# A change to a kernel

A Trainium2 kernel in Tile. Each change is traced through the code before it is run; then its result is given, and at the end why.

## The inputs

From the reference program:

~~~python
D_MODEL = 1024
BATCH = 1
SEQ = 2048
DEPTH = 1
DEC_BATCH = 8
DEC_SEQ = 4
PAST_LEN = 2048
PAGE_SIZE = 128
ATT_HEAD_DIM = 64
ATT_HEADS = (D_MODEL // 2) // ATT_HEAD_DIM
ATT_KV_HEADS = ATT_HEADS // 4
ATT_GROUP = ATT_HEADS // ATT_KV_HEADS
ATT_WIDTH = ATT_HEADS * ATT_HEAD_DIM
WINDOW = 128
NUM_BUCKETS = 32
MAX_DISTANCE = 128
HG_KEY = 128
HG_VAL = 128
HG_HEADS = (D_MODEL // 2) // HG_VAL
HG_WIDTH = HG_HEADS * HG_VAL
HG_FDIM = HG_HEADS * HG_KEY
HG_CHUNK = 64
MIX_WIDTH = ATT_WIDTH + HG_WIDTH
D_FF = ((8 * D_MODEL // 3 + 127) // 128) * 128
CONV_W = 3
RMS_EPS = 1e-6
SPLITS = (ATT_WIDTH, ATT_KV_HEADS * ATT_HEAD_DIM, ATT_KV_HEADS * ATT_HEAD_DIM,
          HG_FDIM, HG_FDIM, HG_WIDTH, HG_WIDTH)
PROJ_WIDTH = sum(SPLITS)
SPLIT_IDX = [sum(SPLITS[:i + 1]) for i in range(len(SPLITS) - 1)]
kernel_name = 'hymba_swa_sink_hgrn2_convffn_step'
_first_inputs = setup_inputs
_narrow_inputs = setup_inputs
~~~

The reference program's inputs, by name, type and shape:

~~~text
x_prompt: float32 [1, 2048, 1024]
x_sample: float32 [8, 4, 1024]
cache_k_win: float32 [1, 8, 128, 2, 64]
cache_v_win: float32 [1, 8, 128, 2, 64]
state_hgrn: float32 [1, 8, 4, 128, 128]
state_conv: float32 [1, 8, 2, 2816]
norm1_g: float32 [1, 1024]
w_in: float32 [1, 1024, 2816]
attn_sinks: float32 [1, 8]
rel_bias: float32 [32, 8]
lb_gamma: float32 [2, 512]
attn_out_g: float32 [1, 512]
hg_out_g: float32 [1, 512]
w_out: float32 [1, 1024, 1024]
norm2_g: float32 [1, 1024]
w_ffn_in: float32 [1, 1024, 5632]
conv_w: float32 [1, 3, 2816]
conv_b: float32 [1, 2816]
w_ffn_out: float32 [1, 2816, 1024]
final_g: float32 [1024]
~~~

## The kernel

This version passes the check below. Parts that the changes do not touch are left out, as marked.

~~~python
from contextlib import ExitStack
import numpy as np
import concourse.bass as bass
import concourse.tile as tile
from concourse import mybir
from concourse._compat import with_exitstack
F32 = mybir.dt.float32
F32R = mybir.dt.float32r
I32 = mybir.dt.int32
U8 = mybir.dt.uint8
BF16 = mybir.dt.bfloat16
AF = mybir.ActivationFunctionType
ALU = mybir.AluOpType
AX = mybir.AxisListType
P = 128
SEQ = 2048
NS = 32
KT = 8
NH = 4
DFF = 2816
NFF = DFF // P
EPS = 1e-6
NEG = -1.0e30
LEVELS = (64, 32, 16, 8, 4, 2)
GROUPS = (2,) * 11
A_ORDER = (6, 7, 8, 9, 10, 11, 12, 13, 0, 1, 2, 3, 4, 5, 14, 15, 16, 17, 18, 19, 20, 21)
MIX_ORDER = (4, 5, 0, 1, 2, 3, 6, 7)
F_ORDER = []
# ... lines 29 to 32 left out
F_LAST = [(f"w_fo{NFF // 2 - 1}", _v, 512) for _v in range(4)]
XTRA = 544
TQ = [512, 512, 512, 544]
BLK = [[(0, 512)]] * 3 + [[(0, 272), (272, 272)]]
V_N1, V_N2, V_NF, V_AG, V_HG, V_LB, V_CW, V_CB, V_SK, V_SR = 0, 8, 16, 24, 28, 32, 40, 106, 128, 136
V_N = 137
C_ID, C_M1 = 0, 128
C_N = 144
ENG = {mybir.EngineType.PE, mybir.EngineType.DVE, mybir.EngineType.Activation}
@with_exitstack
def hybrid_step(ctx, tc, ins, outs):
    nc = tc.nc
    clk = {"pe": 0.0, "act": 0.0, "dve": 0.0}
# ... lines 46 to 48 left out
    HOP = 0.15
    def note(eng, cost, outs, srcs):
        t = clk[eng]
        for n in srcs:
            w = wrote.get(n)
            if w:
                t = max(t, w[0] + HOP * (w[1] != eng))
        for n in outs:
            for w in (wrote.get(n), used.get(n)):
                if w:
                    t = max(t, w[0] + HOP * (w[1] != eng))
        clk[eng] = t = t + cost
        for n in srcs:
            used[n] = (t, eng)
        for n in outs:
            wrote[n] = (t, eng)
        latest[0] = max(latest[0], t)
    def names(*aps):
        return [a.tensor.name for a in aps if hasattr(a, "tensor")]
    def width_of(a):
        return int(np.prod(a.shape[1:]))
    def act(out, in_, func, **kw):
        nc.scalar.activation(out, in_, func, **kw)
        kind = {AF.Exp: "e", AF.Ln: "e", AF.Sigmoid: "s", AF.Silu: "u"}.get(func, table[0])
        note("act", 0.093 + width_of(out) / 1200 + 1.28 * (kind != table[0]),
             names(out, kw.get("accum_out")), names(in_, kw.get("bias"), kw.get("scale")))
        table[0] = kind
    def log_exp_tables():
        nc.scalar.preload_act_table_set("natural_log_exp_and_others")
        note("act", 1.28, [], [])
        table[0] = "e"
    class Vector:
        def __getattr__(self, op):
            def issue(*args, **kw):
                getattr(nc.vector, op)(*args, **kw)
                out = kw.pop("out", args[0] if args else None)
                srcs = names(*args, *kw.values())
                note("dve", 0.065 + width_of(out) / 960, names(out, kw.get("accum_out")), srcs)
            return issue
    dve = Vector()
    def mm(out, lhsT, rhs, start, stop):
        nc.tensor.matmul(out, lhsT=lhsT, rhs=rhs, start=start, stop=stop)
        n = width_of(out)
        note("pe", n / 2400 if lhsT.dtype == F32R else max(0.214, n / 600), names(out), names(lhsT, rhs))
    def tr(out, in_, identity):
        nc.tensor.transpose(out, in_, identity)
        note("pe", 0.107, names(out), names(in_))
    def dma(dst, src):
        nc.sync.dma_start(dst, src)
        for n in names(dst):
            wrote[n] = (max(clk["pe"], used.get(n, (0.0,))[0]) + 3.5, "dma")
    cst = ctx.enter_context(tc.tile_pool(name="cst", bufs=1))
    wp = ctx.enter_context(tc.tile_pool(name="wp", bufs=2))
    xp = ctx.enter_context(tc.tile_pool(name="xp", bufs=1))
    sp = ctx.enter_context(tc.tile_pool(name="sp", bufs=1))
    pg = ctx.enter_context(tc.tile_pool(name="pg", bufs=1, space=bass.MemoryType.PSUM))
    pm = ctx.enter_context(tc.tile_pool(name="pm", bufs=1, space=bass.MemoryType.PSUM))
    dp = ctx.enter_context(tc.tile_pool(name="dp", bufs=1, space=bass.MemoryType.DRAM))
    NX, NA, NB, NL = 50, 8, 7, 5
    NRAW, NPAIR = 2, 3
    def xx(shape, name, dt=F32):
        return xp.tile(shape, dt, tag="xx", name=name, bufs=NX)
    def ta(shape, name, dt=F32):
        return xp.tile(shape, dt, tag="ta", name=name, bufs=NA)
    def tb(shape, name, dt=F32):
        return xp.tile(shape, dt, tag="tb", name=name, bufs=NB)
    def ld(shape, name, dt=F32):
        return xp.tile(shape, dt, tag="ld", name=name, bufs=NL)
    def gbank(shape, name):
        return pg.tile(shape, F32, tag="g", name=name, bufs=2)
    def sbank(shape, name):
        return mbank(shape, name)
    def obank(shape, name):
        return pm.tile(shape, F32, tag="o", name=name, bufs=2)
    def mbank(shape, name):
        return pm.tile(shape, F32, tag="m", name=name, bufs=4)
    ctx.enter_context(tc.manual_schedule(engines=ENG))
    def small(shape, name, bufs=4):
        return sp.tile(shape, F32, tag="s_" + name, name=name, bufs=bufs)
    def hilo(src, hi, lo):
        act(hi, src, AF.Copy)
        dve.tensor_tensor(out=lo, in0=src, in1=hi.bitcast(F32), op=ALU.subtract)
    order = []
    for half in range(2):
        for q in (2 * half, 2 * half + 1):
            order += [("w_in", u, 1024) for u in A_ORDER]
        first = [("w_fi", u, 1024) for u in range(4)]
        order += [("w_out", u, 1024) for u in range(KT)] + first[:2]
        order += [("w_out", u, 1024) for u in range(KT)] + first[2:] + first
        order += F_ORDER + F_LAST * (1 + half)
    wtiles = {}
    raws = {}
    wnext = {"load": 0, "split": 0, "take": 0, "done": 0}
    def load_weights(upto):
        while wnext["load"] < min(upto, wnext["split"] - len(halves) + NRAW, len(order)):
            i = wnext["load"]
            name, u, n = order[i]
            raws[i] = wp.tile([P, 1024], F32, tag="raw", name=f"wr{i}", bufs=NRAW)
            dma(raws[i][:, :n], ins[name][u])
            wnext["load"] += 1
    def split_lo():
        while halves:
            _, raw, hi, lo = halves.pop(0)
            dve.tensor_tensor(out=lo, in0=raw, in1=hi.bitcast(F32), op=ALU.subtract)
    def prefetch(upto):
        load_weights(len(order))
        while wnext["split"] < min(upto, wnext["done"] + NPAIR, len(order)):
            i = wnext["split"]
            n = order[i][2]
            if i not in raws:
                split_lo()
                load_weights(len(order))
            hi = wp.tile([P, 1024], F32R, tag="hl", name=f"wh{i}", bufs=2 * NPAIR)
            lo = wp.tile([P, 1024], F32R, tag="hl", name=f"wl{i}", bufs=2 * NPAIR)
            raw = raws.pop(i)
            act(hi[:, :n], raw[:, :n], AF.Copy)
            halves.append((i, raw[:, :n], hi[:, :n], lo[:, :n]))
            wtiles[i] = (hi, lo)
            wnext["split"] += 1
        load_weights(len(order))
    halves = []
    def take(name, u, width, first=True):
        i = wnext["take"]
        assert order[i][:2] == (name, u), (order[i], name, u)
        if first:
            wnext["done"] = i
        prefetch(i + 1)
        if any(j <= i for j, *_ in halves):
            split_lo()
        wnext["take"] += 1
        n = order[i][2]
        return tuple(t[:, :n].rearrange("p (k f) -> p k f", f=width) for t in wtiles.pop(i))
    def done():
        wnext["done"] = wnext["take"]
    def gemm(out, terms):
        n = 3 * len(terms)
        i = 0
        for wh, wl, xh, xl in terms:
            for a, b in ((wh, xh), (wh, xl), (wl, xh)):
                mm(out, lhsT=a, rhs=b, start=(i == 0), stop=(i == n - 1))
                i += 1
                if i % 4 == 0:
                    poll()
                if 2 * i == n:
                    split_lo()
    lanes = {"n": [], "a": [], "h": []}
    width = {"n": 1, "a": 1, "h": 3}
    AHEAD, BACKLOG = 0.0, 3.0
    def lay(lane, gen):
        lanes[lane].append([gen, 0.0])
        return lanes[lane][-1]
    def advance(lane, entry):
        latest[0] = 0.0
        if next(entry[0], "end") == "end":
            lanes[lane].remove(entry)
        entry[1] = latest[0]
    def poll():
        for lane in lanes:
            for entry in lanes[lane][:width[lane]]:
                now = clk["pe"]
                if entry[1] <= now + AHEAD and max(clk["dve"], clk["act"]) <= now + BACKLOG:
                    advance(lane, entry)
    def tick():
        split_lo()
        prefetch(wnext["take"] + 2)
        poll()
    def work(done, *first):
        split_lo()
        n = 0
        while not done():
            n += 1
            best = min((entry[1] + 2.0 * (lane not in first), i, lane) for lane in lanes
                       for i, entry in enumerate(lanes[lane][:width[lane]]))
            advance(best[2], lanes[best[2]][best[1]])
        if n > 1:
            drained.append((first, n))
    def drain(*names):
        work(lambda: not any(lanes[x] for x in names), *names)
    def apart(gen):
        entry = lay("n", gen)
        work(lambda: entry not in lanes["n"], "n")
    drained = []
    vec = cst.tile([P, V_N], F32, tag="vec", name="vec")
    dma(vec, ins["vec"])
    con = cst.tile([P, C_N], F32, tag="con", name="con")
    dma(con, ins["con"])
    ident = con[:, C_ID:C_ID + P]
    reset = cst.tile([P, XTRA], BF16, tag="reset", name="reset")
# ... lines 237 to 239 left out
    ones = cst.tile([P, P], F32, tag="ones", name="ones")
    nc.gpsimd.memset(ones, 1.0)
    epsc = cst.tile([P, 1], F32, tag="epsc", name="epsc")
    nc.gpsimd.memset(epsc, EPS)
    def rms_rstd(acc, q, dim, name, pcs=None):
        r = tb([P, TQ[q]], f"rs_{name}")
        for o, n in (BLK[q] if pcs is None else pcs):
            ps = mbank([P, n], f"ss_{name}")
            mm(ps, lhsT=ones, rhs=acc[:, o:o + n], start=True, stop=True)
            act(r[:, o:o + n], ps, AF.Ln, scale=1.0 / dim, bias=epsc)
            act(r[:, o:o + n], r[:, o:o + n], AF.Exp, scale=-0.5)
        return r
    def add_square(acc, x, name):
        t = (xx if acc is None and name not in ("an", "n1 ") else tb)([P, x.shape[1]], f"sq_{name.strip()}")
        act(t, x, AF.Square)
        if acc is None:
            return [t]
        sum_squares(acc)
        acc.append(t)
        return acc
    def sum_squares(acc):
        if len(acc) > 1:
            t = acc.pop()
            dve.tensor_tensor(out=acc[0], in0=acc[0], in1=t, op=ALU.add)
        return acc[0]
    accs = {}
    def squares(q, key, get, n, per=2, name=None):
        acc = None
        for k in range(n):
            acc = add_square(acc, get(k), name or key)
            if k % per == per - 1 and k < n - 1:
                yield
            accs[key, q] = acc
        sum_squares(acc)
        yield
    def norm_hilo(q, key, get, n, goff, dim, dst, per=2, inplace=False):
        r = rms_rstd(sum_squares(accs.pop((key, q))), q, dim, f"{key}{q}")
        yield
        pend = None
        for k in range(n + 1):
# ... lines 280 to 286 left out
            if pend is not None:
                h0, hi0 = pend
                lo = xx([P, TQ[q]], f"lo_{key}{q}_{k - 1}_", F32R)
                dve.tensor_tensor(out=lo, in0=h0, in1=hi0.bitcast(F32), op=ALU.subtract)
                dst[0].append(hi0)
                dst[1].append(lo)
            pend = (h, hi)
            if k % per == per - 1 and k < n - 1:
                yield
    xn = {}
    xraw = {}
    def load_x(q, k, alloc=ld):
        t = alloc([P, TQ[q]], f"xr{q}_{k}_")
        dma(t, ins[f"x{q}"][:, k, :])
        return t
    def norm1_sum(q):
        if q == 0:
            xraw[0] = [load_x(q, k, xx) for k in range(KT)]
            return squares(q, "n1", xraw[0].__getitem__, KT)
        return squares(q, "n1", lambda k: load_x(q, k), KT, name="n1 " if q == 2 else "n1")
    def norm1(q):
        xn[q] = ([], [])
        get = xraw[q].__getitem__ if q == 0 else lambda k: load_x(q, k)
        return norm_hilo(q, "n1", get, KT, V_N1, 1024, xn[q], inplace=True)
    log_exp_tables()
    lay("n", norm1_sum(0))
    drain("n")
    prefetch(2)
    split_lo()
    lay("n", norm1(0))
    drain("n")
    xraw.clear()
    lmask = cst.tile([P, 64 * 7], U8, tag="lmask", name="lmask")
    dma(lmask, ins["lmask"])
    one_b = xx([32, 392], "one_b")
    dma(one_b, ins["one_b"])
    msk_b = xx([8, 384], "msk_b")
    dma(msk_b, ins["msk_b"])
    anti = xx([P, P], "anti")
    dma(anti, ins["anti"])
    scr = dp.tile([8, 384], F32, tag="scr", name="scr")
    bias = []
    def build_bias():
        rps = mbank([8, 384], "rps")
        mm(rps, lhsT=one_b[:, 384:392], rhs=one_b[:, :384], start=True, stop=True)
        rsb = xx([8, 384], "rsb")
        dve.tensor_tensor(out=rsb, in0=rps, in1=msk_b, op=ALU.add)
        dma(scr, rsb)
        hks = []
        for h2 in range(4):
            hk = xx([P, 2, 256], "hk")
            s0 = scr[0:1, 0:256]
            dma(hk, bass.AP(tensor=s0.tensor, offset=s0.offset + 2 * h2 * 384,
                                          ap=[[1, P], [384, 2], [1, 256]]))
            hks.append(hk)
        yield
        yield
        for h2 in range(4):
# ... lines 345 to 347 left out
            bt = cst.tile([P, 2, 256], F32, tag=f"bias{h2}", name=f"bias{h2}")
# ... lines 349 to 374 left out
    lbt = cst.tile([P, 3, NH], F32, tag="lbt", name="lbt")
    g0, g1 = vec[:, V_LB:V_LB + 4], vec[:, V_LB + 4:V_LB + 8]
    lm = xx([P, 4], "lm")
# ... lines 378 to 390 left out
    ctail = cst.tile([P, NFF, 2], F32, tag="ctail", name="ctail")
# ... lines 392 to 399 left out
    def prod(q, name, u, w, src, pname):
        xh, xl = src
        for o, n in BLK[q]:
            ps = gbank([P, n], pname)
            gemm(ps, [(w[0][:, k, :], w[1][:, k, :], xh[k][:, o:o + n], xl[k][:, o:o + n]) for k in range(KT)])
            yield o, n, ps
    def att_proj(q):
        T = TQ[q]
# ... lines 408 to 410 left out
        st["kraw"] = sp.tile([P, P + NS], F32, tag="kraw", name="kraw", bufs=1) if q == 3 else None
        for u in range(6):
            if u == 2:
                drain("a")
                qo = st["qo"] = xp.tile([P, 4, T], F32, tag="qo", name=f"qo{q}", bufs=1)
# ... lines 416 to 431 left out
    def attention(q, st):
# ... lines 433 to 435 left out
        def pad_v(src):
            vtp = mbank([P, P], "vtp")
            tr(vtp, src, ident)
            v = xx([P, 8, 64], "vpad", F32R)
            nc.gpsimd.memset(v.bitcast(F32), 0.0)
            src = vtp.rearrange("p (a d) -> p a d", a=2)
            act(v[:, 0:4:3, :], src, AF.Copy)
            dve.tensor_tensor(out=v[:, 4:8:3, :], in0=src, in1=v[:, 0:4:3, :].bitcast(F32), op=ALU.subtract)
            return v
# ... lines 445 to 449 left out
        def split_q(j):
            qh, ql = tb([P, 4, P], "qh", F32R), tb([P, 4, P], "ql", F32R)
            hilo(qo[:, :, j * P:(j + 1) * P], qh, ql)
            qhl[j] = (qh, ql)
# ... lines 454 to 456 left out
        def scores(j, kv):
            has = not (q == 0 and j == 0)
            nk = 256 if has else P
            if j == 0:
                kc = kj if has else (kh[:, 0:P], kl[:, 0:P])
            else:
                kc = (kh[:, (j - 1) * P:(j + 1) * P], kl[:, (j - 1) * P:(j + 1) * P])
            vb = [vlast if j == 0 else vp[j - 1], vp[j]] if has else [vp[j]]
            qh, ql = qhl[j]
            r = slice(64 * kv, 64 * kv + 64)
            mx = small([P, 4], "mx", 2)
            ngm = small([P, 4], "ngm", 2)
            den = small([P, 4], "den", 2)
            es = small([P, 4], "es", 2)
            sink = vec[:, V_SK + 4 * kv:V_SK + 4 * kv + 4]
            pt = []
            for hp in range(2):
                sps_ = sbank([P, 2, nk], "sps")
                for c2 in range(2):
                    c = 2 * hp + c2
                    for i, (a, b) in enumerate(((qh, kc[0]), (qh, kc[1]), (ql, kc[0]))):
                        mm(sps_[:, c2, :], lhsT=a[r, c, :], rhs=b[r, :],
                                         start=(i == 0), stop=(i == 2))
                p_ = ta([P, 2, nk], "pp")
                h0 = 4 * kv + 2 * hp
                for c2 in range(2):
                    c = 2 * hp + c2
                    dve.tensor_tensor_reduce(out=p_[:, c2, :], in0=sps_[:, c2, :],
                                             in1=bias[h0 // 2][:, c2, 256 - nk:256], scale=1.0,
                                             scalar=sink[:, c:c + 1], op0=ALU.add, op1=ALU.max,
                                             accum_out=mx[:, c:c + 1])
                pt.append(p_)
            dve.tensor_scalar(out=ngm, in0=mx, scalar1=-1.0, scalar2=None, op0=ALU.mult)
            dve.tensor_tensor(out=es, in0=sink, in1=mx, op=ALU.subtract)
            act(es, es, AF.Exp)
            for c in range(4):
                act(pt[c // 2][:, c % 2, :], pt[c // 2][:, c % 2, :], AF.Exp, bias=ngm[:, c:c + 1],
                    accum_out=den[:, c:c + 1])
            return j, kv, pt, vb, nk, den, es
        def scale(u):
            j, kv, pt, vb, nk, den, es = u
            dve.tensor_tensor(out=den, in0=den, in1=es, op=ALU.add)
            dve.reciprocal(den, den)
            for c in range(4):
                dve.tensor_scalar(out=pt[c // 2][:, c % 2, :], in0=pt[c // 2][:, c % 2, :],
                                  scalar1=den[:, c:c + 1], scalar2=None, op0=ALU.mult)
            return j, kv, pt, vb, nk
        opsd = {}
        def flip(u, kb):
            j, kv, pt, vb, nk = u
            tp = mbank([P, 4, P], "tp")
            for c in range(4):
                tr(tp[:, c, :], pt[c // 2][:, c % 2, kb * P:(kb + 1) * P], ident)
            th = tb([P, 4, P], "th", F32R)
            tl = tb([P, 4, P], "tl", F32R)
            act(th, tp, AF.Copy)
            dve.tensor_tensor(out=tl, in0=tp, in1=th.bitcast(F32), op=ALU.subtract)
            return u, kb, th, tl
        def values(f):
            (j, kv, pt, vb, nk), kb, th, tl = f
            last = nk // P - 1
            if kv == 0 and kb == 0:
                opsd[j] = obank([P, 4, P], "ops")
            ops = opsd[j].rearrange("p a d -> p (a d)")
            vf = vb[kb].rearrange("p a d -> p (a d)")
            vh, vl = vf[:, P * kv:P * kv + P], vf[:, 256 + P * kv:256 + P * kv + P]
            for i, (a, b) in enumerate(((vh, th), (vh, tl), (vl, th))):
                mm(ops, lhsT=a, rhs=b.rearrange("p a d -> p (a d)"),
                                 start=(kv == 0 and kb == 0 and i == 0), stop=(kv == 1 and kb == last and i == 2))
            if kv == 1 and kb == last:
                act(qo[:, :, j * P:(j + 1) * P], opsd.pop(j), AF.Copy)
        prev = None
        pend = None
        for j in range(4):
            for kv in range(2):
                if pend is not None:
                    values(pend)
                if prev is not None:
                    pend = flip(prev, 0)
                cur = scores(j, kv)
                yield
                if pend is not None:
                    values(pend)
                    pend = flip(prev, 1) if prev[4] > P else None
                prev = scale(cur)
                if kv == 1 and j < 3:
                    split_q(j + 1)
                    vp.append(pad_v(vt[:, (j + 1) * P:(j + 2) * P]))
                yield
        values(pend)
        pend = flip(prev, 0)
        if q < 3:
            kprev[0] = tuple(sp.tile([P, 256], F32R, tag="kj", name=f"kj{q}", bufs=2) for _ in range(2))
            for t, s in zip(kprev[0], (kh, kl)):
                dve.tensor_copy(t[:, 0:P], s[:, 384:512].bitcast(F32))
            vprev[0] = sp.tile([P, P], F32, tag="vlast", name="vlast", bufs=1)
            dve.tensor_copy(vprev[0], vt[:, 384:512])
        yield
        values(pend)
        pend = flip(prev, 1)
        yield
        values(pend)
        yield
        if q == 3:
# ... lines 561 to 577 left out
    def attention_sample(qo, kraw, vt, bias_s):
# ... lines 579 to 602 left out
        for z in range(2):
            sps_ = sbank([P, 160], "spss")
            for b in range(4):
                lq = qbd[:, 4 * z + b].rearrange("p t v c -> p (t v c)")
                mm(sps_[32 * b:32 * b + 32, 0:P], lhsT=lq, rhs=ck[z][:, b, :], start=True, stop=True)
                mm(sps_[32 * b:32 * b + 32, P:160], lhsT=lq, rhs=kraw[:, P:P + NS], start=True, stop=True)
            p_ = xx([P, 160], "pps")
            mx, ngm, es, den = (small([P, 1], n, 2) for n in ("mxs", "ngms", "ess", "dens"))
            dve.tensor_tensor_reduce(out=p_, in0=sps_, in1=bias_s[:, z, :], scale=1.0, scalar=sink,
                                     op0=ALU.add, op1=ALU.max, accum_out=mx)
            dve.tensor_scalar(out=ngm, in0=mx, scalar1=-1.0, scalar2=None, op0=ALU.mult)
            dve.tensor_tensor(out=es, in0=sink, in1=mx, op=ALU.subtract)
            act(es, es, AF.Exp)
            act(p_, p_, AF.Exp, bias=ngm, accum_out=den)
            ps_.append((p_, es, den))
        yield
        for p_, es, den in ps_:
            dve.tensor_tensor(out=den, in0=den, in1=es, op=ALU.add)
            dve.reciprocal(den, den)
            dve.tensor_scalar(out=p_, in0=p_, scalar1=den, scalar2=None, op0=ALU.mult)
        yield
        pts = []
        for p_, es, den in ps_:
            t1 = mbank([P, 2, P], "t1")
            tr(t1[:, 0, :], p_[:, 0:P], ident)
            tr(t1[0:NS, 1, :], p_[:, P:160], ident)
            s1 = xx([P, 2, P], "s1")
            act(s1[:, 0, :], t1[:, 0, :], AF.Copy)
            dve.tensor_copy(s1[0:NS, 1, :], t1[0:NS, 1, :])
            pts.append(s1)
        yield
        ops = obank([P, 8, 4, 2, 4], "opss")
        for z in range(2):
            for b in range(4):
                o_ = ops[:, 4 * z + b].rearrange("p t v c -> p (t v c)")
                mm(o_, lhsT=cv[z][:, b, :], rhs=pts[z][:, 0, 32 * b:32 * b + 32], start=True, stop=False)
                mm(o_, lhsT=vs, rhs=pts[z][0:NS, 1, 32 * b:32 * b + 32], start=False, stop=True)
        for kv in range(2):
            r = slice(64 * kv, 64 * kv + 64)
            for c in range(4):
                dve.tensor_copy(qo[r, c, 512:544].rearrange("p (b t) -> p b t", t=4), ops[r, :, :, kv, c])
    def val_proj(q):
        xh, xl = xn[q]
        vh = [xx([P, 512], f"vh{q}{j}") for j in range(4)]
        if q == 3:
            vh.append(xx([NS, 512], "vhs"))
        for g in range(2):
            ws = [take("w_in", 6 + 2 * g + kh, 256, kh == 0) for kh in range(2)]
            for j, v in enumerate(vh):
                m = P if j < 4 else NS
                c = slice(j * P, j * P + m)
                ps = gbank([m, 256], "gv")
                gemm(ps, [(xh[k][:, c], xl[k][:, c], ws[k // 4][0][:, k % 4, :], ws[k // 4][1][:, k % 4, :])
                          for k in range(KT)])
                act(v[:, 256 * g:256 * g + 256], ps, AF.Copy)
                if j == len(vh) - 1:
                    done()
# ... lines 660 to 662 left out
    def bview(t, b, w=512):
        return t[:, :w].rearrange("p (n two b) -> p n two b", two=2, b=b)
    def head_proj(q, h):
        work(lambda: len(lanes["h"]) <= 2, "h")
        T = TQ[q]
        sg = xx([P, T], "sg")
# ... lines 669 to 683 left out
        tick()
    def gated(q, h, get):
        key = (q, 4 + h)
        t = (tb if key in mixt else xx)([P, TQ[q]], f"mix{q}_{4 + h}")
        get(t)
        if key in mixt:
            dve.tensor_tensor(out=mixt[key], in0=mixt[key], in1=t, op=ALU.mult)
            ready.add(key)
        else:
            mixt[key] = t
    def gate_proj(q, h):
        w = take("w_in", 18 + h, P)
        def get(g):
            for o, n, ps in prod(q, "w_in", 0, w, xn[q], "gg"):
                act(g[:, o:o + n], ps, AF.Sigmoid)
                dve.scalar_tensor_tensor(out=g[:, o:o + n], in0=ps, scalar=vec[:, V_HG + h:V_HG + h + 1],
                                         in1=g[:, o:o + n], op0=ALU.mult, op1=ALU.mult)
        gated(q, h, get)
        log_exp_tables()
        done()
        tick()
    def hgrn(q, h, sg, qs):
        T = TQ[q]
        vh = vhs[q]
        lbc, oml, nml = lbt[:, 0, h:h + 1], lbt[:, 1, h:h + 1], lbt[:, 2, h:h + 1]
        cb = xx([P, T], "cb")
        act(cb, sg, AF.Ln, scale=oml, bias=lbc)
        yield
        dve.tensor_tensor_scan(out=cb, data0=reset[:, :T], data1=cb, initial=0.0, op0=ALU.mult, op1=ALU.add)
        qf = tb([P, T // 2], "qf")
        dve.tensor_scalar(out=qf, in0=sg[:, 1:T:2], scalar1=oml, scalar2=lbc, op0=ALU.mult, op1=ALU.add)
        dve.tensor_tensor(out=qf, in0=qf, in1=qs[:, 1:T:2], op=ALU.mult)
        kk = sg
        dve.tensor_scalar(out=kk, in0=sg, scalar1=nml, scalar2=oml, op0=ALU.mult, op1=ALU.add)
        qfs = None
        if q == 3:
            qfs = small([P, 16], "qfs", 2)
            dve.tensor_copy(qfs, qf[:, 256:272])
        A = xx([P, 4, P], "amat")
        nc.gpsimd.memset(A, 0.0)
        yield
        lev = {}
        def level(b):
            e = ta([P, 512], "lev")
            ev, cv_, qv, kv_ = bview(e, b), bview(cb, b), bview(qs, b), bview(kk, b)
            n = 512 // (2 * b)
            dve.tensor_tensor(out=ev, in0=cv_, in1=cv_[:, :, 0:1, b - 1:b].to_broadcast([P, n, 2, b]), op=ALU.subtract)
            act(ev[:, :, 1, :], ev[:, :, 1, :], AF.Exp)
            act(ev[:, :, 0, :], ev[:, :, 0, :], AF.Exp, scale=-1.0)
            lev[b] = e
        def level2(b):
            ev, qv, kv_ = bview(lev[b], b), bview(qs, b), bview(kk, b)
            dve.tensor_tensor(out=ev[:, :, 1, :], in0=ev[:, :, 1, :], in1=qv[:, :, 1, :], op=ALU.mult)
            dve.tensor_tensor(out=ev[:, :, 0, :], in0=ev[:, :, 0, :], in1=kv_[:, :, 0, :], op=ALU.mult)
        def pairs(b):
            ps = mbank([P, 4, 64], "lps")
            for c in range(4):
                if b == 1:
                    l, r = kk[:, c * P:(c + 1) * P], qf[:, c * 64:c * 64 + 64]
                else:
                    l = lev[b][:, c * P:(c + 1) * P]
                    r = bview(l, b, P)[:, :, 1, :]
# ... lines 746 to 791 left out
        for c in range(4):
            mm(ps[:, c, :], lhsT=kk[:, c * P:(c + 1) * P], rhs=qs[:, c * P:(c + 1) * P], start=True, stop=True)
        dve.copy_predicated(out=A, mask=ident.bitcast(I32).unsqueeze(1).to_broadcast([P, 4, P]), data=ps)
        yield
# ... lines 796 to 798 left out
        kt = tb([P, 4, P], "kt")
        act(kt, ktp, AF.Copy)
        next(smp, None)
        yield
        ups = mbank([P, 4, P], "ups")
# ... lines 804 to 806 left out
        ss = [state[h]]
        sm = ta([P, 3, P], "smid")
        for c in range(4):
            S = ss[-1]
            Sn = sm[:, c, :] if c < 3 else sp.tile([P, P], F32, tag="S", name=f"S{h}", bufs=5)
            if S is None:
                dve.tensor_copy(Sn, ups[:, c, :])
            else:
                dve.scalar_tensor_tensor(out=Sn, in0=S, scalar=ebl[:, c:c + 1], in1=ups[:, c, :], op0=ALU.mult, op1=ALU.add)
            ss.append(Sn)
        state[h] = ss[-1]
        next(smp, None)
        yield
        ops = obank([P, 4, P], "oph")
        for c in range(4):
            mm(ops[:, c, :], lhsT=vh[c][:, hv], rhs=A[:, c, :], start=True, stop=ss[c] is None)
            if ss[c] is not None:
                mm(ops[:, c, :], lhsT=ss[c], rhs=qe[:, c * P:(c + 1) * P], start=False, stop=True)
        osq = tb([P, T], "osq")
        act(osq[:, :512], ops.rearrange("p c t -> p (c t)"), AF.Square)
        pcs = [(0, 512)]
        if q == 3:
            dma(outs["nsp"][:, h, :], state[h])
            ops_s = next(smp)
            act(osq[:, 512:544], ops_s, AF.Square)
            pcs.append((512, NS))
        yield
        r = rms_rstd(osq, q, 128, f"hn{q}{h}", pcs)
        yield
        def get(t):
            dve.tensor_tensor(out=t[:, :512], in0=ops.rearrange("p c t -> p (c t)"), in1=r[:, :512], op=ALU.mult)
            if q == 3:
                dve.tensor_tensor(out=t[:, 512:544], in0=ops_s, in1=r[:, 512:544], op=ALU.mult)
        gated(q, h, get)
        for _ in smp:
            yield
    def hgrn_sample(h, kk, qs, qfs, e, ke, qe, ebl, vh):
        w = slice(512, 544)
        hv = slice(h * P, (h + 1) * P)
        vs = vh[4]
        ev = bview(e, 2, NS)
        dve.tensor_tensor(out=ev[:, :, 1, :], in0=ev[:, :, 1, :], in1=bview(qs[:, w], 2, NS)[:, :, 1, :], op=ALU.mult)
        dve.tensor_tensor(out=ev[:, :, 0, :], in0=ev[:, :, 0, :], in1=bview(kk[:, w], 2, NS)[:, :, 0, :], op=ALU.mult)
        yield
        ps = mbank([NS, 192], "lpss")
        mm(ps[:, 0:16], lhsT=e, rhs=ev[:, :, 1, :], start=True, stop=True)
        mm(ps[:, 16:32], lhsT=kk[:, w], rhs=qfs, start=True, stop=True)
        mm(ps[:, 32:64], lhsT=kk[:, w], rhs=qs[:, w], start=True, stop=True)
        tr(ps[:, 64:192], ke[:, w], ident)
        A = small([NS, NS], "amats", 1)
        nc.gpsimd.memset(A, 0.0)
        dve.copy_predicated(out=bview(A, 2, NS)[:, :, 1, :], mask=lmask[0:NS, 320:336].rearrange("p (n b) -> p n b", b=2),
                            data=ps[:, 0:16].rearrange("p (n b) -> p n b", b=2))
        dve.copy_predicated(out=A[:, 1:NS:2], mask=lmask[0:NS, 384:400], data=ps[:, 16:32])
        dve.copy_predicated(out=A, mask=ident.bitcast(I32)[0:NS, 0:NS], data=ps[:, 32:64])
        kt = ta([NS, P], "kts")
        act(kt, ps[:, 64:192], AF.Copy)
        yield
        s0 = [ld([P, 4, P], "s0") for _ in range(2)]
        for z in range(2):
            dma(s0[z], ins["st"][:, h, 4 * z:4 * z + 4, :])
        yield
        ops_s = sbank([P, NS], "ophs")
        mm(ops_s, lhsT=vs[:, hv], rhs=A, start=True, stop=False)
        for z in range(2):
            for b in range(4):
                bb = 4 * z + b
                mm(ops_s[:, 4 * bb:4 * bb + 4], lhsT=s0[z][:, b, :],
                                 rhs=qe[:, 512 + 4 * bb:516 + 4 * bb], start=False, stop=(bb == 7))
        yield ops_s
        for z in range(2):
            vm = ta([NS, 4, P], "vm")
            dve.tensor_tensor(out=vm, in0=vs[:, hv].unsqueeze(1).to_broadcast([NS, 4, P]),
                              in1=bm[:, 4 * z:4 * z + 4].unsqueeze(2).to_broadcast([NS, 4, P]), op=ALU.mult)
            yield
            ups = mbank([P, 4, P], "upss")
            mm(ups.rearrange("p b v -> p (b v)"), lhsT=kt, rhs=vm.rearrange("p b v -> p (b v)"),
                             start=True, stop=True)
            for b in range(4):
                dve.scalar_tensor_tensor(out=s0[z][:, b, :], in0=s0[z][:, b, :], scalar=ebl[:, 4 + 4 * z + b:5 + 4 * z + b],
                                         in1=ups[:, b, :], op0=ALU.mult, op1=ALU.add)
            dma(outs["nss"][:, h, 4 * z:4 * z + 4, :], s0[z])
    bm = cst.tile([NS, 8], F32, tag="bm", name="bm")
# ... lines 890 to 908 left out
    def split_mix(q):
        mh, ml = mhl[q] = ([], [])
        pend = None
        for k in MIX_ORDER + (None,):
            if k is not None:
                t = mixt.pop((q, k))
                mh.append(xx([P, TQ[q]], f"mh{q}{k}", F32R))
                act(mh[-1], t, AF.Copy)
            if pend is not None:
                t0, h0 = pend
                ml.append(xx([P, TQ[q]], f"ml{q}", F32R))
                dve.tensor_tensor(out=ml[-1], in0=t0, in1=h0.bitcast(F32), op=ALU.subtract)
            pend = (t, mh[-1])
            if len(ml) % 2 == 1:
                yield
    def mixer_out(q):
        t = []
        acc = None
        for u in range(KT):
            xr = ld([P, TQ[q]], f"xo{q}_{u}")
            dma(xr, ins[f"x{q}"][:, u, :])
            t.append(xx([P, TQ[q]], f"x1_{q}{u}"))
            w = take("w_out", u, P)
            for o, n, ps in prod(q, "w_out", u, w, mhl[q], "go"):
                dve.tensor_tensor(out=t[u][:, o:o + n], in0=xr[:, o:o + n], in1=ps, op=ALU.add)
            acc = add_square(acc, t[u], "n2")
            done()
            tick()
        sum_squares(acc)
        del mhl[q]
        x1[q] = t
        accs["n2", q] = acc
    x2 = {}
    def norm2(q):
        x2[q] = ([], [])
        return norm_hilo(q, "n2", x1[q].__getitem__, KT, V_N2, 1024, x2[q])
    def ffn_in(q, gj, qi, yt, wa, wg, j):
        tap = [vec[:, V_CW + 22 * i + j:V_CW + 22 * i + j + 1] for i in range(3)]
        cb = vec[:, V_CB + j:V_CB + j + 1]
        T = TQ[q]
# ... lines 949 to 979 left out
    def y_tile(gj, j, T):
        return xp.tile([P, 4, T], F32R, tag="qo", name=f"yq{j}", bufs=1) if gj else None
    def ffn_chunk(qs, gj, j, yt=None, qi0=0):
        wa = take("w_fi", 2 * j, P)
        wg = take("w_fi", 2 * j + 1, P, False)
        ys = []
        for qi, q in enumerate(qs):
            ys.append(ffn_in(q, gj, qi0 + qi, yt, wa, wg, j))
            if qi == len(qs) - 1:
                done()
            tick()
        return ys
    fi = [0]
    def ffn_out(qs, gi, ys, sums=False):
        G = len(ys)
        for v in range(4):
            wh, wl = take(f"w_fo{gi}", v, 256)
            for qi, q in enumerate(qs):
                for u2 in range(2):
                    f = slice(u2 * P, u2 * P + P)
                    for o, n in BLK[q]:
# ... lines 1001 to 1004 left out
                        t = x1[q][2 * v + u2][:, o:o + n]
                        dve.tensor_tensor(out=t, in0=t, in1=ps, op=ALU.add)
                        split_lo()
                    if sums:
                        accs["nf", q] = add_square(accs.get(("nf", q)), x1[q][2 * v + u2], "nf")
            done()
            tick()
    def final(q):
        x = x1[q]
        r = rms_rstd(sum_squares(accs.pop(("nf", q))), q, 1024, f"fin{q}")
        yield
        for k in range(KT):
            dve.scalar_tensor_tensor(out=x[k], in0=x[k], scalar=vec[:, V_NF + k:V_NF + k + 1], in1=r,
                                     op0=ALU.mult, op1=ALU.mult)
            dma(outs[f"y{q}"][:, k, :], x[k])
            if k % 2 == 1:
                yield
    def until(q):
        work(lambda: all((q, k) in ready for k in range(KT)), "a", "h")
    cst_s = [None]
    last = NFF // 2 - 1
    for half in range(2):
        qa, qb = 2 * half, 2 * half + 1
        qs = (qa, qb)
        mixer(qa, qb)
        mixer(qb)
        until(qa)
        apart(split_mix(qa))
        mixer_out(qa)
        apart(norm2(qa))
        y0 = ffn_chunk((qa,), 0, 0)
        until(qb)
        drain("a", "h")
        if half == 1:
            cst_s[0] = cst.tile([P, NFF, 8, 2], F32, tag="bias0", name="cst_s")
            dma(cst_s[0], ins["conv_s"])
        apart(split_mix(qb))
        mixer_out(qb)
        lay("n", norm2(qb))
        yt = y_tile(1, 1, TQ[qb])
        y1 = ffn_chunk((qa,), 1, 1, yt)
        drain("n")
        y0 += ffn_chunk((qb,), 0, 0)
        y1 += ffn_chunk((qb,), 1, 1, yt, 1)
        pend = (0, [y0, y1])
        for gi in range(1, last + 1):
            ys = [ffn_chunk(qs, 0, 2 * gi)]
            ffn_out(qs, *pend)
            if gi == last and half == 0:
                lay("n", norm1_sum(2))
            ys.append(ffn_chunk(qs, 1, 2 * gi + 1, y_tile(1, 2 * gi + 1, TQ[qb])))
            pend = (gi, ys)
        log_exp_tables()
        if half == 0:
            drain("n")
            lay("n", norm1(2))
            ffn_out(qs, *pend, sums=True)
            drain("n")
            for q in qs:
                lay("n", final(q))
        else:
            for i, q in enumerate(qs):
                ffn_out((q,), pend[0], [y[i:i + 1] for y in pend[1]], sums=True)
                lay("n", final(q))
    drain("n")
    dma(outs["ncp"], ctail)
    dma(outs["ncs"], cst_s[0])
    if drained:
        print("drained", drained)
def _buckets(n):
    n = np.maximum(n, 0)
    nf = np.maximum(n, 1).astype(np.float32)
    large = 16 + (np.log(nf / np.float32(16)) / np.float32(np.log(8.0)) * np.float32(16)).astype(np.int32)
    return np.where(n < 16, n, np.minimum(large, 31))
def _constants():
    con = np.zeros((P, C_N), np.float32)
    con[:, C_ID:C_ID + P] = np.eye(P)
    row = np.arange(P)
    for z in range(2):
        for b in range(8):
            con[:, C_M1 + 8 * z + b] = (row // 32 + 4 * z) == b
    lm = np.zeros((P, 64 * 7), np.uint8)
    s = np.arange(P)[:, None]
    for li, b in enumerate(LEVELS + (1,)):
        i = np.arange(64)
        t = ((i // b) * 2 * b + b + i % b)[None, :]
        lm[:, 64 * li:64 * li + 64] = (s // (2 * b) == t // (2 * b)) & (s % (2 * b) < b)
    u = np.arange(384)
    dist = 255 - u
    ok = (dist >= 0) & (dist < 128)
    onehot = (np.arange(32)[:, None] == _buckets(dist)[None, :]) & ok[None, :]
    msk = np.broadcast_to(np.where(ok, 0.0, NEG).astype(np.float32), (8, 384)).copy()
    sel = np.zeros((4, 8, P), np.float32)
    for r in range(P):
        t, h = (r % 32) // 8, r % 8
        sel[t, h, r] = 1
    bm = np.zeros((NS, 8), np.float32)
    bm[np.arange(NS), np.arange(NS) // 4] = 1
    return con, lm, onehot.astype(np.float32), msk, sel, bm, np.ascontiguousarray(np.eye(P, dtype=np.float32)[::-1])
def _tile_k(w):
    k = w.shape[0] // P
    return w.reshape(k, P, w.shape[1]).transpose(1, 0, 2).reshape(P, -1)
def _layout(i):
    a = {}
    x = np.concatenate([i["x_prompt"][0], i["x_sample"].reshape(NS, 1024)], 0)
    xt = x.T.reshape(KT, P, SEQ + NS).transpose(1, 0, 2)
    for q in range(4):
        a[f"x{q}"] = np.ascontiguousarray(xt[:, :, 512 * q:512 * q + TQ[q]])
    w = i["w_in"][0]
    qa = [np.concatenate([w[:, 64 * c:64 * c + 64], w[:, 256 + 64 * c:320 + 64 * c]], 1) for c in range(4)]
    units = [_tile_k(w[:, 512:640]), _tile_k(w[:, 640:768])] + [_tile_k(t) for t in qa]
    qh, fh, ih, gh = (w[:, 768 + 512 * j:1280 + 512 * j] for j in range(4))
# ... lines 1117 to 1129 left out
    a["w_out"] = np.stack([_tile_k(wo[:, P * u:P * u + P]) for u in range(KT)])
# ... lines 1131 to 1144 left out
    def col(v):
        return v.reshape(-1, P).T
    cw = i["conv_w"][0]
    lb = i["lb_gamma"]
    a["vec"] = np.ascontiguousarray(np.concatenate(
        [col(i["norm1_g"][0]), col(i["norm2_g"][0]), col(i["final_g"]), agp, col(i["hg_out_g"][0]),
         col(lb[0]), col(lb[1]), col(cw[0]), col(cw[1]), col(cw[2]), col(i["conv_b"][0]),
         np.broadcast_to(sink[None, :], (P, 8)), np.tile(sink, 16)[:, None]], 1))
# ... lines 1153 to 1161 left out
OUTS = {
# ... lines 1163 to 1169 left out
    def kv(t):
        return t.T.reshape(1, 1, P, 2, 64)
    def kvs(c, n):
        return np.concatenate([c, n.T.reshape(8, 4, P)], 1).reshape(1, 8, P, 2, 64)
# ... lines 1174 to 1181 left out
def kernel(**inputs):
# ... lines 1183 to 1186 left out
    ins = {n: nc.dram_tensor("in_" + n, a.shape, mybir.dt.from_np(a.dtype), kind="ExternalInput").ap()
           for n, a in arrays.items()}
    outs = {n: nc.dram_tensor("out_" + n, s, F32, kind="ExternalOutput").ap() for n, s in OUTS.items()}
# ... lines 1190 to 1194 left out
    return tuple(np.ascontiguousarray(t, dtype=np.float32) for t in res)
~~~

## The check

Each version is built for the chip and then run in the instruction-level simulator with its race detector on. The run must end, and the outputs must be finite and agree with the reference within bounds. A version can fail by a data race, a semaphore race, a deadlock, NaN or inf, wrong values, a read of memory that it has not written, or a refusal by the build. The simulator fills memory that was never written with NaN and refuses most reads of bytes that still belong to an earlier tile. Tile gives a tile its slot at its first write; tiles of one tag take their slots in the order in which the code first writes them, while other ready work may be reordered; a deadlock over slots is found when the kernel is built.

## Change 1, to the kernel above

~~~diff
--- before.py
+++ after.py
@@ -83,13 +83,13 @@
                 getattr(nc.vector, op)(*args, **kw)
                 out = kw.pop("out", args[0] if args else None)
                 srcs = names(*args, *kw.values())
-                note("dve", 0.065 + width_of(out) / 960, names(out, kw.get("accum_out")), srcs)
+                note("dve", 0.065 + 0.065 * (op == "scalar_tensor_tensor") + width_of(out) / 960, names(out, kw.get("accum_out")), srcs)
             return issue
     dve = Vector()
     def mm(out, lhsT, rhs, start, stop):
         nc.tensor.matmul(out, lhsT=lhsT, rhs=rhs, start=start, stop=stop)
         n = width_of(out)
-        note("pe", n / 2400 if lhsT.dtype == F32R else max(0.214, n / 600), names(out), names(lhsT, rhs))
+        note("pe", 0.008 + (n / 2400 if lhsT.dtype == F32R else max(0.214, n / 600)), names(out), names(lhsT, rhs))
     def tr(out, in_, identity):
         nc.tensor.transpose(out, in_, identity)
         note("pe", 0.107, names(out), names(in_))
@@ -133,8 +133,7 @@
         for q in (2 * half, 2 * half + 1):
             order += [("w_in", u, 1024) for u in A_ORDER]
         first = [("w_fi", u, 1024) for u in range(4)]
-        order += [("w_out", u, 1024) for u in range(KT)] + first[:2]
-        order += [("w_out", u, 1024) for u in range(KT)] + first[2:] + first
+        order += [("w_out", u, 1024) for u in range(KT)] * 2 + first * 2
         order += F_ORDER + F_LAST * (1 + half)
     wtiles = {}
     raws = {}
@@ -193,7 +192,10 @@
                     split_lo()
     lanes = {"n": [], "a": [], "h": []}
     width = {"n": 1, "a": 1, "h": 3}
-    AHEAD, BACKLOG = 0.0, 3.0
+    AHEAD, BACKLOG = {"n": 2.5, "a": 0.0, "h": 0.0}, 3.0
+    NSC = 2
+    SHY = 1.0
+    PEN = 2.0
     def lay(lane, gen):
         lanes[lane].append([gen, 0.0])
         return lanes[lane][-1]
@@ -206,18 +208,19 @@
         for lane in lanes:
             for entry in lanes[lane][:width[lane]]:
                 now = clk["pe"]
-                if entry[1] <= now + AHEAD and max(clk["dve"], clk["act"]) <= now + BACKLOG:
+                slack = BACKLOG if lane == "n" or not lanes["n"] else SHY
+                if entry[1] <= now + AHEAD[lane] and max(clk["dve"], clk["act"]) <= now + slack:
                     advance(lane, entry)
     def tick():
         split_lo()
-        prefetch(wnext["take"] + 2)
+        prefetch(wnext["take"] + 3)
         poll()
     def work(done, *first):
         split_lo()
         n = 0
         while not done():
             n += 1
-            best = min((entry[1] + 2.0 * (lane not in first), i, lane) for lane in lanes
+            best = min((entry[1] + PEN * (lane not in first), i, lane) for lane in lanes
                        for i, entry in enumerate(lanes[lane][:width[lane]]))
             advance(best[2], lanes[best[2]][best[1]])
         if n > 1:
@@ -498,8 +501,11 @@
             dve.tensor_tensor(out=den, in0=den, in1=es, op=ALU.add)
             dve.reciprocal(den, den)
             for c in range(4):
-                dve.tensor_scalar(out=pt[c // 2][:, c % 2, :], in0=pt[c // 2][:, c % 2, :],
-                                  scalar1=den[:, c:c + 1], scalar2=None, op0=ALU.mult)
+                p_ = pt[c // 2][:, c % 2, :]
+                if c < NSC:
+                    act(p_, p_, AF.Copy, scale=den[:, c:c + 1])
+                else:
+                    dve.tensor_scalar(out=p_, in0=p_, scalar1=den[:, c:c + 1], scalar2=None, op0=ALU.mult)
             return j, kv, pt, vb, nk
         opsd = {}
         def flip(u, kb):
@@ -711,10 +717,10 @@
         yield
         dve.tensor_tensor_scan(out=cb, data0=reset[:, :T], data1=cb, initial=0.0, op0=ALU.mult, op1=ALU.add)
         qf = tb([P, T // 2], "qf")
-        dve.tensor_scalar(out=qf, in0=sg[:, 1:T:2], scalar1=oml, scalar2=lbc, op0=ALU.mult, op1=ALU.add)
+        act(qf, sg[:, 1:T:2], AF.Identity, scale=oml, bias=lbc)
         dve.tensor_tensor(out=qf, in0=qf, in1=qs[:, 1:T:2], op=ALU.mult)
         kk = sg
-        dve.tensor_scalar(out=kk, in0=sg, scalar1=nml, scalar2=oml, op0=ALU.mult, op1=ALU.add)
+        act(kk, sg, AF.Identity, scale=nml, bias=oml)
         qfs = None
         if q == 3:
             qfs = small([P, 16], "qfs", 2)
@@ -1031,16 +1037,17 @@
         until(qa)
         apart(split_mix(qa))
         mixer_out(qa)
-        apart(norm2(qa))
-        y0 = ffn_chunk((qa,), 0, 0)
         until(qb)
         drain("a", "h")
         if half == 1:
             cst_s[0] = cst.tile([P, NFF, 8, 2], F32, tag="bias0", name="cst_s")
             dma(cst_s[0], ins["conv_s"])
         apart(split_mix(qb))
+        lay("n", norm2(qa))
         mixer_out(qb)
+        drain("n")
         lay("n", norm2(qb))
+        y0 = ffn_chunk((qa,), 0, 0)
         yt = y_tile(1, 1, TQ[qb])
         y1 = ffn_chunk((qa,), 1, 1, yt)
         drain("n")
~~~

### Trace

1. The hunks in order.
- H1: the cost estimates in `note` for `scalar_tensor_tensor` and `mm`. Python floats only; they steer `poll` and `work`.
- H2: `order` becomes w_out×8 twice, then `first` twice. Touches tags "raw" and "hl".
- H3: `AHEAD` per lane, constants `NSC`, `SHY`, `PEN`; `poll` slack; `tick` prefetches `take + 3`.
- H4: `scale` moves heads c=0,1 to ScalarE: `act(p_, p_, AF.Copy, scale=den[:, c:c + 1])`, tag "ta" in place, `den` as pointer.
- H5: `qf` (tag "tb") and `kk` (tag "xx", in place on `sg`) move to ScalarE `AF.Identity` with pointers from `lbt`.
- H6: `norm2(qa)` is laid on lane "n" during `mixer_out(qb)`; `ffn_chunk((qa,), 0, 0)` moves behind `lay("n", norm2(qb))`. Touches "xx", "tb", "ta", PSUM tags "m" and "g", `x2`, `accs`.

2. H2 against H6: does the assert in `take` hold? New takes per half: 2×22 w_in, `mixer_out(qa)` w_out 0..7, `mixer_out(qb)` w_out 0..7, `ffn_chunk((qa,),0,0)` w_fi 0,1, `ffn_chunk((qa,),1,1)` w_fi 2,3, then qb: 0,1 and 2,3. The list is `w_out * 2 + first * 2` = 0..7, 0..7, 0,1,2,3, 0,1,2,3. Each entry matches.

3. `prefetch(take + 3)`: can it overrun "hl" (6 slots)? The loop is capped by `wnext["done"] + NPAIR`. After `done()`, done = take = i, so split runs to i+3: pairs i, i+1, i+2 = 6 tiles, reusing slots whose gemms are already issued. In `ffn_chunk` over two quarters, the first `tick` has done = i, take = i+2; the cap min(i+5, i+3) = i+3 gives 6 tiles again. For "raw" (2 slots): `load_weights` stops at `split - len(halves) + NRAW`. With split = s and raws s, s+1 loaded, the loop splits both, halves = 2, bound s+2, no load. The third trip finds `i not in raws`, runs `split_lo()`, which issues the last readers of both raws, then loads. The DMA waits only on instructions already issued.

4. H4. `Copy` with a `[P,1]` fp32 SBUF scale computes in·den, the same product as the removed `tensor_scalar`. `den` is written by `dve.reciprocal(den, den)` just before; Tile tracks that read-after-write across engines. c=0,1 are both `pt[0]`, c=2,3 both `pt[1]`, so each tile stays on one engine. Is a pointer scale legal with Copy? The Trainium skill, "ScalarE: Activation LUTs", states that scale and bias may be immediates or per-partition pointers, and that copy and identity sit in every table set, so the Exp neighbours need no switch. The Trainium skill, "ScalarE activation tables: per-element evaluation and per-set limits", notes that Copy gets special operand handling in the compiler without saying what; only a scale is passed here, no bias. A small build risk remains.

5. H5. Old `qf` = sg·oml + lbc; new is Identity(oml·sg + lbc). Old `kk` = sg·nml + oml; new is the same. Only the rounding differs (one fused step). Operand order: `cb` reads `sg` on ScalarE, `qf` reads `sg[:, 1:T:2]` (256 or 272 elements, matching `[P, T // 2]`), then `kk` overwrites `sg`. All three name the same tile, so Tile orders the overwrite after both reads. The pointers `oml`, `lbc` are fp32 SBUF columns of `lbt`; `nml` is its third row, already read by the removed line.

6. H6, data order. `norm2(qa)` sets `x2[qa]` at the call; the generator pops `accs["n2", qa]`, set at the end of `mixer_out(qa)`. `drain("n")` completes all 8 hi/lo pairs before `ffn_chunk((qa,), 0, 0)` reads `x2[qa]`. `norm2(qb)` needs `accs["n2", qb]`, set before its `lay`; the second `drain("n")` precedes the qb chunks. The order of `ffn_in` for chunk j stays qa then qb, so the `ctail` hand-over is unchanged. `cst_s` (half 1) is now loaded before y0, earlier than any `ffn_in` of that half, and still after `drain("a", "h")`, by which point the last readers of tag "bias0" have been issued. The removed `apart(norm2(qa))` carried only a Python-side drain, replaced by `drain("n")`.

7. H6, slots of "xx" (50). Is the live count exceeded?
- During `until(qb)`/`drain("a","h")`: old code held x1[qa] 8 + x2[qa] 16 = 24 plus qb's lanes. New code holds x1[qa] 8 + `sq_n2` 1 = 9. Lower.
- During `mixer_out(qb)`, worst case at u=7: mhl[qb] 16 + x1[qa] 8 + x2[qa] up to 16 + x1[qb] 8 + `sq_n2` for qb 1 = 49; qa's accumulator dies at `rms_rstd`, before any hi/lo tile. Old code held the same plus y0, which would be 51 if y0 were two "xx" tiles. That disagrees with NX = 50 in passing code, so y0 or some hi tiles live elsewhere; `ffn_in` and lines 280-286 of `norm_hilo` are left out. Either way the new peak is not above the old one, apart from a transient `h` tile of `norm_hilo`: 50 at most if it is "xx".
- During `norm2(qb)`: x1 16 + x2[qa] 16 + x2[qb] 16 = 48, plus y0. The old code ran `norm2(qb)` beside y1 with y0 already live, the same total.

8. H6, "tb" (7) and PSUM. In `mixer_out(qb)`: `add_square` holds one or two "tb" tiles, `norm_hilo` holds `rs_n2` plus about two working tiles: 5 of 7, with lanes "a" and "h" empty. PSUM: `rms_rstd` takes "m" (4 slots, otherwise idle), `prod` takes "g" (2). `poll` runs inside an open gemm group, but `ss_n2` is a different live tile, hence a different bank, so its `start=True` clears no bits of the gemm's bank. For qa = 2, BLK is (0,512): one full bank.

9. H1/H3, changed interleaving. Can a lane read a half-made value? `gated` may be re-entered from `poll` inside `gate_proj`'s `get`: `key in mixt` is False at allocation, and if hgrn's `gated` for the same head runs inside, it stores `mixt[key]`; on return the check is made again, multiplies and marks ready. The product is right. Waits on lanes are by condition (`until`, `drain`, `len(lanes["h"]) <= 2`), not by estimated time. `SHY` only delays lanes a/h while "n" is occupied; `work` ignores it, so Python cannot loop forever. What the estimates do change is how many "ta" (8), "tb" (7), "m" (4), "o" (2) tiles are open at once. Example: "o" is shared by attention's `ops` and up to three hgrn `oph`. An exhausted tag whose release is issued later on the same in-order engine would deadlock at build. `AHEAD["n"] = 2.5` starts `norm1` earlier beside a/h lanes, raising "xx" pressure in `mixer`, which is left out. No cycle can be built from the printed lines.

10. Weighing. No fault is certain. Possible ones, ranked: a slot deadlock from the new interleaving (step 9, and the near-full count of step 7); a refusal of Copy with a pointer scale (step 4). The riskiest new access is `ffn_chunk((qa,), 0, 0)` reading `x2[qa]`, closed by the added `drain("n")` after `mixer_out(qb)`. The forecast is a pass, with deadlock as the main alternative.

Verdict before the run: it passes the check (chance of passing: 62 in 100).

### Result

The version deadlocked.

~~~text
DeadlockException: Deadlock detected!
Tile amats_13385 (needed by I-13386, InstMemset from kernel.py::863) is waiting for a slot of tag 's_amats' of pool 'sp' (bufs=1); all of that tag's slots are held by amats_13038.
Tile cst_s_15264 (needed by I-15265, InstDMACopy from kernel.py::97) is waiting for a slot of tag 'bias0' of pool 'cst' (bufs=1); all of that tag's slots are held by bias0_490.
Tile xo0_5_4255 (needed by I-4256, InstDMACopy from kernel.py::97) is waiting for a slot of tag 'ld' of pool 'xp' (bufs=5); all of that tag's slots are held by xo0_0_3866, xo0_1_3920, xo0_2_3986, xo0_3_4091, xo0_4_4159.
Tile ops_2504 (needed by I-2505, InstMatmult from kernel.py::90) is waiting for a slot of tag 'o' of pool 'pm' (bufs=2); all of that tag's slots are held by oph_2484, oph_2494.
Tile wr33_2706 (needed by I-2707, InstDMACopy from kernel.py::97) is waiting for a slot of tag 'raw' of pool 'wp' (bufs=2); all of that tag's slots are held by wr31_2476, wr32_2555.
If the tiles on a line above must be live at the same time, raise bufs= for their tag or give some of them another tag.
  line 1197, in kernel: with tile.TileContext(nc) as tc:
~~~

## Trying a fix

Step 9 named this place: tag 'o' (bufs=2) is held by oph_2484 and oph_2494 when attention's matmul I-2505 needs ops_2504. The queued `rms_rstd` matmuls behind it must run before either is released. The repair tried here is to gate generators entering an 'o' allocation.

~~~diff
--- before.py
+++ after.py
@@ -197,12 +197,17 @@
     SHY = 1.0
     PEN = 2.0
+    o_want, o_held = [False], [0]
+    def can_go(entry):
+        return not (entry[2] and o_held[0] >= 2)
     def lay(lane, gen):
-        lanes[lane].append([gen, 0.0])
+        lanes[lane].append([gen, 0.0, False])
         return lanes[lane][-1]
     def advance(lane, entry):
         latest[0] = 0.0
+        o_want[0] = False
         if next(entry[0], "end") == "end":
             lanes[lane].remove(entry)
         entry[1] = latest[0]
+        entry[2] = o_want[0]
     def poll():
         for lane in lanes:
@@ -210,5 +215,5 @@
                 now = clk["pe"]
                 slack = BACKLOG if lane == "n" or not lanes["n"] else SHY
-                if entry[1] <= now + AHEAD[lane] and max(clk["dve"], clk["act"]) <= now + slack:
+                if can_go(entry) and entry[1] <= now + AHEAD[lane] and max(clk["dve"], clk["act"]) <= now + slack:
                     advance(lane, entry)
     def tick():
@@ -222,5 +227,5 @@
             n += 1
             best = min((entry[1] + PEN * (lane not in first), i, lane) for lane in lanes
-                       for i, entry in enumerate(lanes[lane][:width[lane]]))
+                       for i, entry in enumerate(lanes[lane][:width[lane]]) if can_go(entry))
             advance(best[2], lanes[best[2]][best[1]])
         if n > 1:
@@ -524,4 +529,5 @@
             if kv == 0 and kb == 0:
                 opsd[j] = obank([P, 4, P], "ops")
+                o_held[0] += 1
             ops = opsd[j].rearrange("p a d -> p (a d)")
             vf = vb[kb].rearrange("p a d -> p (a d)")
@@ -532,4 +538,5 @@
             if kv == 1 and kb == last:
                 act(qo[:, :, j * P:(j + 1) * P], opsd.pop(j), AF.Copy)
+                o_held[0] -= 1
         prev = None
         pend = None
@@ -541,4 +548,5 @@
                     pend = flip(prev, 0)
                 cur = scores(j, kv)
+                o_want[0] = kv == 1
                 yield
                 if pend is not None:
@@ -637,4 +645,5 @@
             dve.tensor_copy(s1[0:NS, 1, :], t1[0:NS, 1, :])
             pts.append(s1)
+        o_want[0] = True
         yield
         ops = obank([P, 8, 4, 2, 4], "opss")
@@ -823,6 +832,8 @@
         state[h] = ss[-1]
         next(smp, None)
+        o_want[0] = True
         yield
         ops = obank([P, 4, P], "oph")
+        o_held[0] += 1
         for c in range(4):
             mm(ops[:, c, :], lhsT=vh[c][:, hv], rhs=A[:, c, :], start=True, stop=ss[c] is None)
@@ -845,4 +856,5 @@
                 dve.tensor_tensor(out=t[:, 512:544], in0=ops_s, in1=r[:, 512:544], op=ALU.mult)
         gated(q, h, get)
+        o_held[0] -= 1
         for _ in smp:
             yield
~~~

A generator whose next step takes an 'o' tile now stays put while two are held. A holder never asks for a second, so a holder can always advance and issue its last read before the new matmul. No bank is added. Held-back generators keep their 'ta', 'tb' and 'xx' tiles longer, and those tags or the single 's_amats' slot may hide a second deadlock under the new interleaving; hence only moderate confidence. Chance of passing: 60 in 100.

The patched version passed the check.

The run confirms that holding back a third claimant clears the reported deadlock in the simulator's check; the patched version was not run on a chip. The patch cures the fault: while two "o" tiles are counted as held, it keeps back only a generator whose next step takes another, and all other steps of attention and `hgrn` may still interleave. The flag in `attention_sample` relies on left-out lines to pass its yield on. No run tested it alone. "s_amats", `bufs=1` and held across two yields, has no such guard.

## Why change 1 failed

The code and the message give the rule: a third "o" tile must not be written before the work that releases an earlier one is issued, where that release needs, directly or through other engines, a later instruction on the engine that makes the first write. Before the change no line counted open "o" tiles either; the estimates, thresholds and choice of engines happened to avoid this order. Which hunk tipped it was not run. The Trainium skill, "PSUM — Partial Sum Buffer", states that matmuls start and complete in program order.

On a chip. The build stops while the instructions are being ordered, so no program exists and nothing reaches a chip.

The trace in hindsight. Step 9 named the place: `"o" is shared by attention's ops and up to three hgrn oph`. It then closed with "No cycle can be built from the printed lines", which is false. It never worked the example through. The printed `"h": 3`, the two yields between `obank([P, 4, P], "oph")` and `gated(q, h, get)`, and the two slots of "o" would have shown it. The exact order needed the estimates and `mixer`, but an unguarded four-for-two claim should have put deadlock above a pass in step 10, which ranked it first only among the faults.

Step 3's counts hold. Step 7's 49 adds up, and "xx" is not in the message; the patched version leaves `NX` at 50. It also keeps Copy with a pointer scale, so the refusal that step 4 thought possible did not occur in the build.

To carry over. When a change alters how generators are interleaved in a fixed issue order, be it by cost estimates, by thresholds or by work moved to another engine, count for each tag held across a yield how many generators can hold it against `bufs`. Where claimants exceed slots and no line guards the allocation, check whether the release needs, directly or through other engines, a later instruction on the engine that makes the first write.
